# A change to a kernel

A Trainium2 kernel in Tile. Each change is traced through the code before it is run; then its result is given, and at the end why.

## The inputs

From the reference program:

~~~python
D_MODEL = 1024
BATCH = 1
SEQ = 256
DEPTH = 2
GRID_W = 64
CTX_LEN = 256
RMS_EPS = 1e-6
ROPE_BASE = 10000.0
N_MOD = 6
RET_HEADS = 4
RET_DK = 64
RET_DV = 128
RET_CHUNK = 128
CONV_WIDTH = 512
MLA_HEADS = 8
MLA_Q_RANK = 384
MLA_KV_RANK = 256
MLA_NOPE = 64
MLA_ROPE = 32
MLA_V = 64
ATTN_BLOCK = 128
N_BRANCH = 3
N_EXPERTS = 16
N_GROUPS = 4
EXPERTS_PER_GROUP = N_EXPERTS // N_GROUPS
TOP_K = 2
D_EXPERT = 512
IN_SIZES = (RET_HEADS * RET_DK, RET_HEADS * RET_DK, RET_HEADS * RET_DV, RET_HEADS * RET_DV,
            CONV_WIDTH, CONV_WIDTH, CONV_WIDTH, MLA_Q_RANK, MLA_KV_RANK, MLA_ROPE, N_BRANCH * D_MODEL)
IN_COLS = sum(IN_SIZES)
kernel_name = "hybrid_retention_conv_mla_moe_dit"
_drawn_inputs = setup_inputs
def setup_inputs(seed: int = 0) -> dict:
    key = jax.random.key(seed)
    ks = jax.random.split(key, 32)
    f32 = jnp.float32
    def nrm(k, shape, scale):
        return jax.random.normal(k, shape, f32) * scale
    base_decay = jnp.log(2.0 ** (5.0 + jnp.arange(RET_HEADS, dtype=f32)) - 1.0)
    return {
        'x': nrm(ks[0], (BATCH, SEQ, D_MODEL), 1.0),
        'c': nrm(ks[1], (BATCH, D_MODEL), 1.0),
        'ctx': nrm(ks[2], (BATCH, CTX_LEN, D_MODEL), 1.0),
        'c_ctx': nrm(ks[3], (D_MODEL,), 1.0),
        'w_ada': nrm(ks[4], (DEPTH, D_MODEL, N_MOD * D_MODEL), 0.5 * D_MODEL ** -0.5),
        'b_ada': nrm(ks[5], (DEPTH, N_MOD * D_MODEL), 0.02),
        'norm1': 1.0 + nrm(ks[6], (DEPTH, D_MODEL), 0.05),
        'norm2': 1.0 + nrm(ks[7], (DEPTH, D_MODEL), 0.05),
        'w_in': nrm(ks[8], (DEPTH, D_MODEL, IN_COLS), D_MODEL ** -0.5),
        'ret_decay': base_decay[None, None, :] + nrm(ks[9], (DEPTH, 2, RET_HEADS), 0.1),
        'ret_gn': 1.0 + nrm(ks[10], (DEPTH, RET_HEADS * RET_DV), 0.05),
        'w_ret_o': nrm(ks[11], (DEPTH, RET_HEADS * RET_DV, D_MODEL), (RET_HEADS * RET_DV) ** -0.5),
        'conv_w': nrm(ks[12], (DEPTH, CONV_WIDTH, 3), 3.0 ** -0.5),
        'w_conv_o': nrm(ks[13], (DEPTH, CONV_WIDTH, D_MODEL), CONV_WIDTH ** -0.5),
        'mla_q_norm': 1.0 + nrm(ks[14], (DEPTH, MLA_Q_RANK), 0.05),
        'w_uq': nrm(ks[15], (DEPTH, MLA_Q_RANK, MLA_HEADS * (MLA_NOPE + MLA_ROPE)), MLA_Q_RANK ** -0.5),
        'mla_kv_norm': 1.0 + nrm(ks[16], (DEPTH, MLA_KV_RANK), 0.05),
        'w_ukv': nrm(ks[17], (DEPTH, MLA_KV_RANK, MLA_HEADS * (MLA_NOPE + MLA_V)), MLA_KV_RANK ** -0.5),
        'w_mla_o': nrm(ks[18], (DEPTH, MLA_HEADS * MLA_V, D_MODEL), (MLA_HEADS * MLA_V) ** -0.5),
        'w_out': nrm(ks[19], (DEPTH, D_MODEL, D_MODEL), D_MODEL ** -0.5),
        'w_router': nrm(ks[20], (D_MODEL, N_EXPERTS), D_MODEL ** -0.5),
        'router_bias': nrm(ks[21], (N_EXPERTS,), 0.01),
        'w1': nrm(ks[22], (DEPTH, N_EXPERTS, D_MODEL, D_EXPERT), D_MODEL ** -0.5),
        'w3': nrm(ks[23], (DEPTH, N_EXPERTS, D_MODEL, D_EXPERT), D_MODEL ** -0.5),
        'w2': nrm(ks[24], (DEPTH, N_EXPERTS, D_EXPERT, D_MODEL), D_EXPERT ** -0.5),
        'final_norm': 1.0 + nrm(ks[25], (D_MODEL,), 0.05),
    }
def setup_inputs(seed=0):
    import zlib
    import numpy as np
    out = dict(_drawn_inputs(seed))
    spreads = {}
    factors = {'ret_gn': 3.972, 'mla_q_norm': 8.0, 'mla_kv_norm': 4.624}
    for name, (base, spread) in spreads.items():
        noise = np.random.default_rng([zlib.crc32(name.encode()), seed]).standard_normal(out[name].shape)
        drawn = base * np.exp(spread * noise) if base else spread * noise
        out[name] = __import__('jax').numpy.asarray(drawn.astype(out[name].dtype))
    for name, factor in factors.items():
        out[name] = (out[name] * factor).astype(out[name].dtype)
    return out
~~~

## The kernel

This version passes the check below. Parts that the changes do not touch are left out, as marked.

~~~python
import math
from contextlib import ExitStack, nullcontext
import numpy as np
import concourse.bass as bass
import concourse.tile as tile
from concourse import mybir
from concourse._compat import with_exitstack
F32 = mybir.dt.float32
F32R = mybir.dt.float32r
F16 = mybir.dt.float16
I32 = mybir.dt.int32
AF = mybir.ActivationFunctionType
ALU = mybir.AluOpType
AX = mybir.AxisListType
P = 128
D = 1024
KD = D // P
L = 256
NTOK = 2 * L
GRID_W = 64
DEPTH = 2
NE = 16
NG = 4
DE = 512
CAP = 112
LAST = 2
GP_MIX = (0, 4)
GP_MOE = (6, 6)
EPS = 1e-6
MLA_H = 8
MLA_SCALE = (64 + 32) ** -0.5
C_Q, C_K, C_V, C_PG, C_PB, C_PC, C_PX = 0, 256, 512, 1024, 1536, 2048, 2560
C_PQ, C_PKV, C_PKR, C_GATE = 3072, 3456, 3712, 3744
_CW = [("ident", 128), ("perm_r", 128), ("perm_m", 128), ("ones", 128), ("cos_r", 256), ("sin_r", 256),
       ("cos_m", 256), ("sin_m", 256), ("delta", 384),
       ("tri", 128), ("iota", 128), ("iota512", 512), ("tokid", 4), ("ew", 16), ("gw", 4), ("ecap", 16), ("low", 16)]
_CO = {}
# ... lines 38 to 41 left out
CWIDTH = _off
C_MOE = _CO["tri"][0]
def _consts():
    c = np.zeros((P, CWIDTH), np.float32)
    def put(name, v):
        o, w = _CO[name]
        c[:, o:o + w] = v
# ... lines 49 to 62 left out
    def inv(half):
        return (f32(10000.0) ** (-np.arange(half, dtype=f32) / f32(half))).astype(f32)
# ... lines 65 to 85 left out
def tile_hybrid(ctx, tc, x, c, ctxt, c_ctx, w_ada, b_ada, norm1, norm2, w_in, ret_decay, ret_gn, w_ret_o,
# ... lines 87 to 89 left out
    PS = bass.MemoryType.PSUM
    V, A, G, TE = nc.vector, nc.scalar, nc.gpsimd, nc.tensor
    def pool(name, side="left", space=None):
        kw = dict(name=name, bufs=1, reuse_waits="tile")
        if space is None:
            kw["side"] = side
        else:
            kw["space"] = space
        return tc.tile_pool(**kw)
    base = ctx.enter_context(pool("base"))
    uid = [0]
    def nm(s):
        uid[0] += 1
        return f"{s}_{uid[0]}"
    def small(tag, shape, bufs=2, dt=F32):
        return base.tile(shape, dt, name=nm(tag), tag="s_" + tag, bufs=bufs)
    cst = base.tile([P, C_MOE], F32, name="cst")
    cmoe = [None]
    def C(name):
        o, w = _CO[name]
        return cst[:, o:o + w] if o < C_MOE else cmoe[0][:, o - C_MOE:o - C_MOE + w]
    ident = C("ident")
    cols = base.tile([P, 18], F32, name="cols")
    convc = base.tile([P, 3, 8], F32, name="convc")
    sC = base.tile([P, KD, 32], F32, name="sC")
    lg = base.tile([P, 16], F32, name="lg")
    wr = base.tile([P, KD, NE], F32, name="wr")
    rb = base.tile([P, NE], F32, name="rb")
    mfeat = base.tile([P, DEPTH, 2, KD, 2], F32, name="mfeat")
    modd = [tc.dram_tile([2, 6 * D], F32, name=f"modd{l}") for l in range(DEPTH)]
    h2d = tc.dram_tile([NTOK, D], F32, name="h2d")
    yd = tc.dram_tile([1 + NE * CAP, D], F32, name="yd")
    psa = ctx.enter_context(pool("psa", space=PS))
    def run(gen):
        try:
            while True:
                next(gen)
        except StopIteration as e:
            return e.value
    def interleave(ga, ta, gb, tb):
        pa = pb = 0.0
        live = [True, True]
# ... lines 132 to 141 left out
    def mm3(ps, wp, xp, first, last):
        TE.matmul(ps, wp[0], xp[0], start=first, stop=False)
        TE.matmul(ps, wp[0], xp[1], start=False, stop=False)
        TE.matmul(ps, wp[1], xp[0], start=False, stop=last)
    def rstd_of(dst, ssq, n, x_, t_, act=False):
        V.tensor_scalar(x_, ssq, n * EPS, None, op0=ALU.add)
        V.tensor_scalar(dst.bitcast(I32), x_.bitcast(I32), -0.5, float(0x5F3759DF), op0=ALU.mult, op1=ALU.add)
        for s_ in (3.0, 12.0, 768.0):
            if act:
                A.activation(t_, dst, AF.Square)
                V.tensor_tensor(t_, t_, x_, op=ALU.mult)
            else:
                V.scalar_tensor_tensor(t_, dst, x_, dst, op0=ALU.mult, op1=ALU.mult)
            V.scalar_tensor_tensor(dst, t_, s_, dst, op0=ALU.subtract, op1=ALU.mult)
    def rstd_scale(n):
        return -math.sqrt(n) / 8192.0
    def row_rstd(src, scratch):
        ss = small("ss", [P, 4])
        A.activation(scratch, src, AF.Square, accum_out=ss[:, 0:1])
        rstd_of(ss[:, 1:2], ss[:, 0:1], D, ss[:, 2:3], ss[:, 3:4])
        return ss[:, 1:2]
    ROW_SCALE = rstd_scale(D)
    def hi_lo(hi, lo, src):
        A.copy(hi, src)
        V.tensor_tensor(lo, src, hi.bitcast(F32), op=ALU.subtract)
    def col(l, name):
        o, n = {"gn": (0, 4), "qn": (4, 3), "kvn": (7, 2)}[name]
        return cols[:, 9 * l + o:9 * l + o + n]
    class Ada:
        def __init__(self, l, b, pool, bufs, tps, alloc):
            self.l, self.b, self.pool, self.bufs, self.tps, self.alloc = l, b, pool, bufs, tps, alloc
            self.ps = None
            self.w = {}
# ... lines 175 to 189 left out
        def load(self, k):
            l, b = self.l, self.b
            w = self.pool.tile([P, 2048], F32, name=nm("adaw"), tag="adaw", bufs=self.bufs)
            nc.sync.dma_start(w, w_ada[l, k * P:(k + 1) * P, b * 2048:(b + 1) * 2048])
            self.w[k] = w
        def step(self, k):
# ... lines 196 to 198 left out
            if k == 0:
                self.ps = psa.tile([P, 512], F32, name=nm("psa"), tag="psa")
# ... lines 201 to 208 left out
        def finish(self):
            l, b = self.l, self.b
            m = self.bias[0]
            V.tensor_tensor(m, self.ps, m, op=ALU.add)
            if b != 1:
                q = slice(64, 128) if b == 0 else slice(0, 64)
                V.scalar_tensor_tensor(m[q, :], m[q, :], 1.0, self.bias[1][q, :], op0=ALU.add, op1=ALU.mult)
            if b == 0:
                pt = self.tps()
                for j in range(4):
                    TE.transpose(pt[:, j * P:(j + 1) * P], m[:, j * P:(j + 1) * P], ident)
                tv = pt.rearrange("p (j g r) -> p j g r", g=4, r=32)
                for n in range(2):
                    for kk in range(2):
                        V.tensor_copy(mfeat[:, l, n, 4 * kk:4 * kk + 4, :], tv[:, :, 2 * n + kk, 0:2])
            else:
                for g in range(4):
                    nc.gpsimd.dma_start(modd[l][:, b * 2048 + g * 512:b * 2048 + (g + 1) * 512],
                                        m[32 * g:32 * g + 2, :])
    def mod_row(pl, l, n, s, tag, bufs, queue=nc.sync):
        t = pl.tile([P, D], F32, name=nm("mr"), tag=tag, bufs=bufs)
        queue.dma_start(t, modd[l][s, n * D:(n + 1) * D].partition_broadcast(P))
        return t
    resid = None
    for l in range(DEPTH):
        T0 = 0 if l == 0 else 2
        NTT = 4 - T0
        q0 = T0 * P
        NQ = NTOK - q0
        streams = [(0, 0, L), (1, L, L)] if l == 0 else [(1, 0, L)]
        NS = len(streams)
# ... lines 240 to 245 left out
        def ps_tile():
            return pp.tile([P, 512], F32, name=nm("ps"), tag="ps", bufs=7)
        NT2 = 5 if l == 0 else 6
        def t2():
            return mx.tile([P, 512], F32, name=nm("t2"), tag="t2", bufs=NT2)
        NRAW, NHL = (3, 3) if l == 0 else (4, 3)
        turn_no = [0]
        def low_engine(every):
            turn_no[0] += 1
            return G if every and turn_no[0] % every == 0 else V
        def load(src, kt, n, heads=None, alt=None):
            raw = mx.tile([P, 1024], F32, name=nm("wraw"), tag="wraw", bufs=NRAW)
            if alt is None:
                hi = mx.tile([P, 1024], F32R, name=nm("whi"), tag="whi", bufs=NHL)
                lo = mx.tile([P, 1024], F32R, name=nm("wlo"), tag="wlo", bufs=NHL)
# ... lines 261 to 269 left out
            else:
                c_, cut = heads
                H = n // c_
# ... lines 273 to 281 left out
        def fill(n=1):
            for _ in range(n):
                if todo:
                    a, k = todo.pop(0)
                    a.step(k)
        hh = hx.tile([P, KD, NTOK], F32R, name=f"hh{l}", tag="hh")
        hl = hx.tile([P, KD, NTOK], F32R, name=f"hl{l}", tag="hl")
        mT, mh = [], []
        def modulate(src, k, s, n=1):
            hf = t2()
            hv = hf[:, :n * L].rearrange("p (a n) -> p a n", n=L)
            for a in range(n):
                V.tensor_scalar(hv[:, a, :], src[:, a, :], mfeat[:, l, 1, k + a, s:s + 1],
                                mfeat[:, l, 0, k + a, s:s + 1], op0=ALU.mult, op1=ALU.add)
            ks, cs = slice(k, k + n), slice(s * L, s * L + L)
            rounded.append(A.copy(hh[:, ks, cs], hv).ins)
            modulated.append(V.tensor_tensor(hl[:, ks, cs], hv, hh[:, ks, cs].bitcast(F32), op=ALU.subtract).ins)
        rounded, modulated = [], []
        if l == 0:
            xin = base.tile([P, 4, D], F32, name="xin", tag="resid")
            xT = base.tile([P, KD, 2 * L], F32, name="xT", tag="zz")
            cr = ma.tile([16, P], F32, name="cr", tag="cr")
            rows = ma.tile([18, P], F32, name="rows")
            convr = ma.tile([8, 384], F32, name="convr")
# ... lines 306 to 321 left out
            zrow = ma.tile([8, P], F32, name="zrow")
# ... lines 323 to 354 left out
            for t in range(4):
                sq = ma.tile([P, D], F32, name=nm("sq"), tag="sq")
# ... lines 357 to 375 left out
        else:
            def norm1_g(s):
                xn = ma.tile([P, 2, D], F32, name=nm("xn"), tag="qT")
                with ExitStack() as behind:
# ... lines 380 to 382 left out
                    for t in range(2):
                        sq = ma.tile([P, D], F32, name=nm("sq"), tag="kt")
# ... lines 385 to 395 left out
            for tg, n, b in (("pe", 512, 3), ("sc", 4 * L, 2), ("vv", 2048, 1), ("u", 516, 1), ("bh", 1536, 1)):
                ma.tile([P, n], F32, name=nm("first"), tag=tg, bufs=b)
            run(norm1_g(1))
            context = (None for _ in ())
        def proj_g(c0, n=P, t0=q0, t1=NTOK):
            wp = load(w_in[l, :, c0:c0 + n], KD, n)
            ps = ps_tile()
            for k in range(KD):
                mm3(ps[:n, :t1 - t0], (wp[0][:, k, :], wp[1][:, k, :]),
                    (hh[:, k, t0:t1], hl[:, k, t0:t1]), k == 0, k == KD - 1)
                if k % 3 == 2:
                    yield 9 * 0.42 * (t1 - t0)
            fill()
            yield 6 * 0.42 * (t1 - t0)
            return ps
        def proj(*a, **k):
            return run(proj_g(*a, **k))
        def merge_g(br, w_o, yh, yl):
            wp = None
            for o in range(KD):
# ... lines 416 to 425 left out
                if br == 1:
                    mT.append(mx.tile([P, NQ], F32, name=nm("mT"), tag="mT", bufs=KD))
                    V.scalar_tensor_tensor(mT[o], th[:, :NQ], 1.0, ps[:, :NQ], op0=ALU.add, op1=ALU.mult)
                else:
# ... lines 430 to 432 left out
                    else:
                        V.tensor_tensor(th[:, :NQ], mT[o], th[:, :NQ], op=ALU.add)
                        mh.append(mx.tile([P, NQ], F32R, name=nm("mh"), tag="mT", bufs=KD))
# ... lines 436 to 439 left out
        T_MERGE = 8 * 36 * 0.42 * NQ
        if l == 0:
            def branch_tile(name, tag):
                t = base.tile([P, 2, 4, NQ], F32R, name=f"{name}{l}", tag=tag)
                return t[:, 0], t[:, 1]
        else:
            bt = []
            def branch_tile(name, tag):
                if not bt:
                    bt.append(base.tile([P, 2, 2, 4, NQ], F32R, name="bt", tag="zz"))
                i = 0 if tag == "resid" else 1
                return bt[0][:, i, 0], bt[0][:, i, 1]
        for j in range(4):
# ... lines 453 to 458 left out
            u = ma.tile([P, 2, L + 2], F32, name=nm("u"), tag="u")
# ... lines 460 to 481 left out
        qT = ma.tile([P, 2, NTOK], F32, name=f"rq{l}", tag="bh")
        kT = ma.tile([P, 2, NTOK], F32, name=f"rk{l}", tag="bl")
        def rot(dst, ps, width, cosT, sinT, perm, rows_=P):
            A.copy(dst, ps[:rows_, :width])
            lt = slice(width - L, width)
            sw = ps_tile()
            TE.matmul(sw[:rows_, :L], C(perm)[:rows_, :rows_], dst[:, lt], start=True, stop=True)
            sn = t2()
            V.tensor_tensor(sn[:rows_, :L], sw[:rows_, :L], sinT[:rows_, :], op=ALU.mult)
            V.tensor_tensor(dst[:, lt], dst[:, lt], cosT[:rows_, :], op=ALU.mult)
            V.tensor_tensor(dst[:, lt], dst[:, lt], sn[:rows_, :L], op=ALU.add)
        for j in range(2):
            ps = proj(C_Q + j * P)
            rot(qT[:, j, :NQ], ps, NQ, cos_r, sin_r, "perm_r")
            ps = proj(C_K + j * P, t0=0)
            rot(kT[:, j, :], ps, NTOK, cos_r, sin_r, "perm_r")
        vr = ma.tile([P, 4, 512], F32, name=f"vr{l}", tag="vv")
        vps = [ps_tile() for _ in range(4)]
# ... lines 500 to 514 left out
        def decay_tables(h):
            E = ma.tile([P, 2, 2, 384], F32, name=nm("E"), tag="kt")
# ... lines 517 to 528 left out
        def retention_g():
            Eh = None
            st = {}
            def scores(h, s, c0, w, kts, half):
                sc = st[h, s]
                sps = ps_tile()
                for a in range(2):
                    kt = kts[2 * half + a]
                    hp = slice(64 * (h % 2), 64 * (h % 2) + 64)
                    TE.matmul(sps[:, a * L:a * L + L], kT[hp, h // 2, kt * P:(kt + 1) * P],
                              qT[hp, h // 2, c0:c0 + w], start=True, stop=True)
                cross = int(s == 1 and half == 0)
                for a in range(2):
                    V.scalar_tensor_tensor(sc[:, 2 * half + a, :], sps[:, a * L:a * L + L], 0.125,
                                           Eh[:, h % 2, cross, P - a * P:P - a * P + L], op0=ALU.mult, op1=ALU.mult)
            def norm(h):
                yps, sq = st.pop(("y", h)), st.pop(("sq", h))
                gps = ps_tile()
                TE.matmul(gps[:, :NQ], C("ones"), sq[:, :NQ], start=True, stop=True)
                rs, r1 = t2(), t2()
                rstd_of(rs[:, :NQ], gps[:, :NQ], 128, r1[:, :NQ], sq[:, :NQ], act=True)
                V.scalar_tensor_tensor(rs[:, :NQ], yps[:, :NQ], col(l, "gn")[:, h:h + 1], rs[:, :NQ],
                                       op0=ALU.mult, op1=ALU.mult)
                av = st.pop(("av", h))
                V.scalar_tensor_tensor(av[:, :NQ], av[:, :NQ], 0.5, rs[:, :NQ], op0=ALU.mult, op1=ALU.mult)
                hi_lo(zh[:, h, :], zl[:, h, :], av[:, :NQ])
            for h in range(4):
# ... lines 556 to 558 left out
                av = ma.tile([P, 512], F32, name=nm("av"), tag="pe", bufs=3)
# ... lines 560 to 562 left out
                for s, c0, w in streams:
                    kts = [0, 1] if s == 0 else [0, 1, 2, 3]
                    st[h, s] = ma.tile([P, 4, L], F32, name=nm("sc"), tag="sc", bufs=2)
# ... lines 566 to 586 left out
        def feat_norm(pss, t0, gcol):
            n, w = len(pss), NTOK - t0
            gps = ps_tile()
            for j in range(n):
# ... lines 591 to 593 left out
            rs, r1, r2 = (ma.tile([P, 512], F32, name=nm("rs"), tag="pe", bufs=3) for _ in range(3))
            rstd_of(rs[:, :w], gps[:, :w], n * P, r1[:, :w], r2[:, :w], act=True)
            th_ = ma.tile([P, n, 512], F32R, name=nm("bh"), tag="bh")
            tl_ = ma.tile([P, n, 512], F32R, name=nm("bl"), tag="bl")
# ... lines 598 to 603 left out
        def mla_projections_g():
# ... lines 605 to 609 left out
            QT = ma.tile([96, MLA_H, NQ], F32, name=f"QT{l}", tag="qT")
            ps = yield from proj_g(C_PKR, n=32, t0=0)
            kr = ma.tile([32, NTOK], F32, name=nm("kr"), tag="u")
            rot(kr, ps, NTOK, cos_m, sin_m, "perm_m", 32)
            yield 430
            wa, wb = (ma.tile([P, 2, 1024], F32R, name=nm("wq"), tag=tg) for tg in ("kt", "vv"))
            alts = [(wa[:, 0, :], wa[:, 1, :]), (wb[:, 0, :], wb[:, 1, :]),
                    [ma.tile([P, 1024], F32R, name=nm("wq"), tag="sc", bufs=2) for _ in range(2)]]
# ... lines 618 to 637 left out
            vm = ma.tile([P, 4, 512], F32, name=f"vm{l}", tag="vv")
            mla.update(QT=QT, kr=kr, kvh=kvh, kvl=kvl, vm=vm)
        def mixers_g():
            yield from retention_g()
            yield from mla_projections_g()
        T_RET = 4 * (24 * 0.42 * NQ + NS * 3 * 850 + 900)
        T_MLP = 3 * 24 * 0.42 * NQ + 3 * 24 * 216 + 54 * 0.42 * NQ + 4000
        interleave(mixers_g(), T_RET + T_MLP, merge_g(1, w_conv_o, ych, ycl), T_MERGE)
        QT, kr, kvh, kvl, vm = (mla[n] for n in ("QT", "kr", "kvh", "kvl", "vm"))
        def keys_values(h):
            wk = load(w_ukv[l, :, h * 128:(h + 4) * 128], 2, 512, (128, 64))
            K_ = ma.tile([96, 4, NTOK], F32, name=nm("KT"), tag="kt")
# ... lines 650 to 669 left out
        def attention_g():
# ... lines 671 to 673 left out
            KT = None
            def probs(u):
# ... lines 676 to 683 left out
                pe = ma.tile([P, 512], F32, name=nm("pe"), tag="pe", bufs=3)
# ... lines 685 to 689 left out
            def turn(u):
# ... lines 691 to 693 left out
                if qt == 0 and h % 2 == 0:
                    if s == 0:
                        st["PT", s] = ma.tile([P, 2, 2, L], F32, name=nm("PT"), tag="sc", bufs=2)
                    else:
                        st["PT", s] = mx.tile([P, 2, 4, L], F32, name=nm("PT"), tag="adaw", bufs=l + 1)
# ... lines 699 to 705 left out
            def output(j, s, c0):
                nk = 2 if s == 0 else 4
                PT = st.pop(("done", j, s))
# ... lines 709 to 721 left out
            KT = yield from keys_values(0)
            for i in range(n + 2):
                if i < n:
                    u = units[i]
                    if u[0] == 4 and u[1] == streams[0][0] and u[3] == 0:
                        KT = yield from keys_values(4)
# ... lines 728 to 742 left out
        cmoe[0] = me.tile([P, CWIDTH - C_MOE], F32, name=nm("cmoe"), tag="cmoe")
# ... lines 744 to 746 left out
        NA, NB = (7, 6) if l == 0 else (5, 6)
# ... lines 748 to 758 left out
        def prefetch(upto):
            while len(raws) < min(upto, len(pieces)):
                i = len(raws)
                src, kt = pieces[i]
                if i % (NA + NB) < NA:
                    raw = me.tile([P, 1024], F32, name=nm("eraw"), tag="eraw", bufs=NA)
                else:
                    raw = mg.tile([P, 1024], F32, name=nm("eraw"), tag="eraw2", bufs=NB)
                nc.sync.dma_start(raw.rearrange("p (k n) -> p k n", k=kt), src.rearrange("(k p) n -> p k n", p=P))
                raws.append(raw)
        def queued(ins):
            return tc.issue_after(ins) if ins is not None else nullcontext()
        def weights(after=(None, None)):
# ... lines 772 to 774 left out
            hi = me2.tile([P, 1024], F32R, name=nm("ehi"), tag="ehi", bufs=NEH)
            lo = me2.tile([P, 1024], F32R, name=nm("elo"), tag="elo", bufs=NEH)
# ... lines 777 to 798 left out
        if l == 0:
            resid = base.tile([P, 4, D], F32, name="resid", tag="resid")
            nc.sync.dma_start(resid[:, 0:2, :], ctxt[0].rearrange("(t p) d -> p t d", p=P))
            nc.sync.dma_start(resid[:, 2:4, :], x[0].rearrange("(t p) d -> p t d", p=P))
        else:
            h2h = me.tile([P, 2, D], F32R, name="h2h", tag="h2h")
            h2l = me.tile([P, 2, D], F32R, name="h2l", tag="h2l")
        h2 = {}
        wo_alt = mx.tile([P, 2, 1024], F32R, name=f"woalt{l}", tag="adaw", bufs=l + 1)
        def update(ps, t, cs):
            T = T0 + t
            tmp = t2()
            V.tensor_tensor(tmp, ps, mrow[2, T // 2][:, cs], op=ALU.mult)
            V.tensor_tensor(resid[:, T, cs], resid[:, T, cs], tmp, op=ALU.add)
        def norm2_rows(t):
            T = T0 + t
            hr = h2[t]
            G.tensor_tensor(hr, resid[:, T, :], mrow[4, T // 2], op=ALU.mult)
            V.scalar_tensor_tensor(hr, hr, rstd2[t], mrow[3, T // 2], op0=ALU.mult, op1=ALU.add)
            nc.gpsimd.dma_start(h2d[t * P:(t + 1) * P, :], hr)
            if l == 1:
                hi_lo(h2h[:, t, :], h2l[:, t, :], hr)
        rows34 = me.tile([32, P], F32, name=nm("rows34"), tag="rows34")
# ... lines 822 to 827 left out
        cols34 = me.tile([P, 2, 2, KD], F32, name=nm("cols34"), tag="cols34")
        V.tensor_copy(cols34.rearrange("p a s k -> p (a s k)"), ps34[:, :32])
        wrs, lc = {}, {}
        for s, _, _ in streams:
            w3_, wrs[s] = (me.tile([P, KD, NE], F32, name=nm("wrs"), tag="wrs", bufs=2 * NS) for _ in range(2))
# ... lines 833 to 836 left out
            lc[s] = me.tile([P, NE], F32, name=nm("lc"), tag="lc", bufs=NS)
# ... lines 838 to 841 left out
        def half_logits(t, half):
            T = T0 + t
            cs = slice(half * 512, half * 512 + 512)
            if half == 0:
                h2[t] = mg.tile([P, D], F32, name=nm("h2"), tag="xe", bufs=2)
# ... lines 847 to 857 left out
        def logits(t):
            ss = small("ss", [P, 4])
            V.tensor_tensor(ss[:, 0:1], ssq2[:, t, 0:1], ssq2[:, t, 1:2], op=ALU.add)
            rstd_of(ss[:, 1:2], ss[:, 0:1], D, ss[:, 2:3], ss[:, 3:4])
            rstd2[t] = ss[:, 1:2]
            lt = small("lt", [P, NE])
            V.scalar_tensor_tensor(lt, lps[0][:, t * NE:(t + 1) * NE], ss[:, 1:2], lc[(T0 + t) // 2],
                                   op0=ALU.mult, op1=ALU.add)
            select(t, lt)
# ... lines 867 to 872 left out
        def first_max(v, n, wname, dst):
            m = small("m", [P, 1], 4)
            e_ = small("e" + wname, [P, n])
            V.tensor_reduce(m, v, axis=AX.X, op=ALU.max)
            V.scalar_tensor_tensor(e_, v, m, C(wname), op0=ALU.is_equal, op1=ALU.mult)
            m = small("m", [P, 1], 4)
            V.tensor_reduce(m, e_, axis=AX.X, op=ALU.max)
            V.tensor_scalar(dst, e_, m, None, op0=ALU.is_equal)
# ... lines 881 to 889 left out
            gs = small("gs", [P, NG])
            V.tensor_reduce(gs, pr, axis=AX.X, op=ALU.max)
            first_max(gs, NG, "gw", og[:, t, :])
            pen = small("pen", [P, NG])
            V.tensor_scalar(pen, og[:, t, :], 1.0, 1e30, op0=ALU.subtract, op1=ALU.mult)
            V.tensor_tensor(b4, b4, pen.unsqueeze(2).to_broadcast([P, NG, 4]), op=ALU.add)
            first_max(bi, NE, "ew", o1[:, t, :])
            V.scalar_tensor_tensor(bi, o1[:, t, :], -2e30, bi, op0=ALU.mult, op1=ALU.add)
            first_max(bi, NE, "ew", o2[:, t, :])
            V.tensor_tensor(sel[:, t, :], o1[:, t, :], o2[:, t, :], op=ALU.add)
            if t + 1 < NTT:
                V.tensor_tensor(cum[:, t + 1, :], cum[:, t, :], sel[:, t, :], op=ALU.add)
                V.tensor_tensor(cumg[:, t + 1, :], cumg[:, t, :], og[:, t, :], op=ALU.add)
        vps = [ps_tile() for _ in range(NTT)]
        for kk in range(4):
            wp = load(w_out[l, 2 * kk * P:(2 * kk + 2) * P, 0:512], 2, 512)
            for t in range(NTT):
                for k2 in range(2):
                    k = 2 * kk + k2
                    tt = slice(t * P, (t + 1) * P)
                    mm3(vps[t], (mh[k][:, tt], ml[k // 4][:, k % 4, tt]), (wp[0][:, k2, :], wp[1][:, k2, :]),
                        k == 0, k == KD - 1)
        for t in range(NTT):
            update(vps[t], t, slice(0, 512))
        wps = [load(w_out[l, 2 * kk * P:(2 * kk + 2) * P, 512:1024], 2, 512,
                    alt=(wo_alt[:, 0, :], wo_alt[:, 1, :]) if kk == 3 else None) for kk in range(4)]
        lps[0] = ps_tile()
        for t in range(NTT + 1):
            if t < NTT:
                ps = ps_tile()
                for k in range(KD):
                    tt = slice(t * P, (t + 1) * P)
                    mm3(ps, (mh[k][:, tt], ml[k // 4][:, k % 4, tt]),
                        (wps[k // 2][0][:, k % 2, :], wps[k // 2][1][:, k % 2, :]), k == 0, k == KD - 1)
                update(ps, t, slice(512, 1024))
                half_logits(t, 0)
            if t > 0:
                half_logits(t - 1, 1)
                logits(t - 1)
                norm2_rows(t - 1)
        stP.close()
        stB.close()
        me2 = stM.enter_context(pool(f"mf{l}"))
        pp = stM.enter_context(pool(f"pm{l}", space=PS))
        NEH = 6 if l == 0 else 4
        def ps_tile():
            return pp.tile([P, 512], F32, name=nm("ps"), tag="ps", bufs=5)
        def ytiles():
            return [pp.tile([P, 512], F32, name=nm("py"), tag="py", bufs=2) for _ in range(2)]
        def et(tag, shape, dt=F32, bufs=1):
            return me2.tile(shape, dt, name=nm(tag), tag=tag, bufs=bufs)
        def sm(tag, *shape, dt=F32):
            return et(tag, [P, NTT] + list(shape), dt)
        def bc(ap, n):
            return ap.unsqueeze(len(ap.shape)).to_broadcast(list(ap.shape) + [n])
        def row(name, n):
            return C(name).unsqueeze(1).to_broadcast([P, NTT, n])
        def positions(sel, cum, n):
            pps = ps_tile()
            TE.matmul(pps[:, :NTT * n], C("tri"), sel, start=True, stop=False)
            TE.matmul(pps[:, :NTT * n], C("ones"), cum, start=False, stop=True)
            flat = "p t e -> p (t e)"
            keep, posm, posn = sm("keep", n), sm("posm", n), sm("posn", n)
            V.scalar_tensor_tensor(keep.rearrange(flat), pps[:, :NTT * n], float(cap), sel.rearrange(flat),
                                   op0=ALU.is_lt, op1=ALU.mult)
            V.scalar_tensor_tensor(posm.rearrange(flat), pps[:, :NTT * n], 1.0, keep.rearrange(flat),
                                   op0=ALU.add, op1=ALU.mult)
            A.copy(posn.rearrange(flat), pps[:, :NTT * n])
            return posn, keep, posm
        sc_, oge = sm("sc_", NE), sm("oge", NE)
        w1_, w2_ = sm("w1_"), sm("w2_")
        def token_gates():
            V.tensor_scalar(sc_, tz, 0.5, 0.5, op0=ALU.mult, op1=ALU.add)
            for ww, oo in ((w1_, o1), (w2_, o2)):
                V.tensor_tensor(oge, oo, sc_, op=ALU.mult)
                V.tensor_reduce(ww, oge, axis=AX.X, op=ALU.add)
            den = sm("den")
            V.tensor_tensor(den, w1_, w2_, op=ALU.add)
            V.reciprocal(den, den)
            V.tensor_tensor(w1_, w1_, den, op=ALU.mult)
            V.tensor_tensor(w2_, w2_, den, op=ALU.mult)
        def up(x):
            ps = ps_tile()
            for kk in range(4):
                wp = weights()
                for k2 in range(2):
                    k = 2 * kk + k2
                    mm3(ps[:cap, :], (x[0][:, k, :], x[1][:, k, :]), (wp[0][:, k2, :], wp[1][:, k2, :]),
                        k == 0, k == KD - 1)
            return ps
        def act(p1, p3, gate):
            th = et("eth", [P, 512], bufs=2)
            A.activation(th[:cap, :], p1[:cap, :], AF.Tanh, scale=0.5)
            V.scalar_tensor_tensor(th[:cap, :], th[:cap, :], 1.0, p1[:cap, :], op0=ALU.add, op1=ALU.mult)
            V.scalar_tensor_tensor(th[:cap, :], th[:cap, :], gate, p3[:cap, :], op0=ALU.mult, op1=ALU.mult)
            return th
        def down(th, yps, first, last):
            tp = ps_tile()
            for j in range(4):
                TE.transpose(tp[:, j * cap:(j + 1) * cap], th[:cap, j * P:(j + 1) * P], ident[:cap, :cap])
            if l == 0:
                gh, gl = (et(tg, [P, 4, cap], F32R, 2) for tg in ("gh", "gl"))
            else:
                gg = mg.tile([P, 2, 4, cap], F32R, name=nm("gg"), tag="xe", bufs=2)
                gh, gl = gg[:, 0], gg[:, 1]
            tv = tp[:, :4 * cap].rearrange("p (j n) -> p j n", n=cap)
            split = (A.activation(gh, tv, AF.Copy, scale=0.5).ins,
                     V.scalar_tensor_tensor(gl, tv, 0.5, gh.bitcast(F32), op0=ALU.mult, op1=ALU.subtract).ins)
            for k in range(4):
                wp = weights(split if used[0] >= len(pieces) - 4 else (None, None))
                for half in range(2):
                    cs = slice(half * 512, half * 512 + 512)
                    mm3(yps[half][:cap, :], (gh[:, k, :], gl[:, k, :]), (wp[0][:, 0, cs], wp[1][:, 0, cs]),
                        first and k == 0, last and k == 3)
        def gates(dst):
            V.tensor_tensor(dst, o1, bc(w1_, NE), op=ALU.mult)
            V.tensor_tensor(oge, o2, bc(w2_, NE), op=ALU.mult)
            V.tensor_tensor(dst, dst, oge, op=ALU.add)
        def overflow(sel_, keep_, n):
            ov = sm("ov", n)
            V.tensor_tensor(ov, sel_, keep_, op=ALU.subtract)
            cnt = et("cnt", [P, 1])
            V.tensor_reduce(cnt, ov.rearrange("p t n -> p (t n)"), axis=AX.X, op=ALU.add)
            cp = ps_tile()
            TE.matmul(cp[:1, :1], cnt, C("ones")[:, 0:1], start=True, stop=True)
            ci = et("ci", [1, 1], I32)
            V.tensor_copy(ci, cp[:1, :1])
            return ov, ci
        def beyond(ci, gov):
            flag = nc.values_load(ci[0:1, 0:1], min_val=0, max_val=2 * NTOK)
            with tc.If(flag > 0):
                with tc.For_i(0, NE) as e:
                    for t in range(NTT):
                        T = T0 + t
                        hr = me.tile([P, D], F32, name=nm("hr"), tag="eraw", bufs=NA)
                        nc.scalar.dma_start(hr, h2d[t * P:(t + 1) * P, :])
                        xT = me.tile([P, KD, P], F32, name=nm("xT"), tag="eraw", bufs=NA)
                        for half in range(2):
                            tp = ps_tile()
                            for j in range(4):
                                k = 4 * half + j
                                TE.transpose(tp[:, j * P:(j + 1) * P], hr[:, k * P:(k + 1) * P], ident)
                            V.tensor_copy(xT[:, 4 * half:4 * half + 4, :], tp.rearrange("p (j n) -> p j n", n=P))
                        hps = []
                        for w in (w1, w3):
                            ps = ps_tile()
                            for kk in range(4):
                                raw = me.tile([P, 2, 512], F32, name=nm("eraw"), tag="eraw", bufs=NA)
                                src = w[l, bass.ds(e, 1), 2 * kk * P:(2 * kk + 2) * P, :]
                                nc.sync.dma_start(raw, src.rearrange("o (k p) n -> p (o k) n", p=P))
                                for k2 in range(2):
                                    k = 2 * kk + k2
                                    TE.matmul(ps, xT[:, k, :], raw[:, k2, :], start=(k == 0), stop=(k == KD - 1))
                            hps.append(ps)
                        th = et("eth", [P, 512], bufs=2)
                        A.activation(th, hps[0], AF.Tanh, scale=0.5)
                        V.scalar_tensor_tensor(th, th, 1.0, hps[0], op0=ALU.add, op1=ALU.mult)
                        V.scalar_tensor_tensor(th, th, gov[:, t, 0:1], hps[1], op0=ALU.mult, op1=ALU.mult)
                        tp = ps_tile()
                        for j in range(4):
                            TE.transpose(tp[:, j * P:(j + 1) * P], th[:, j * P:(j + 1) * P], ident)
                        gT = et("eth", [P, 512], bufs=2)
                        V.tensor_scalar(gT, tp, 0.5, None, op0=ALU.mult)
                        yps = ytiles()
                        for k in range(4):
                            raw = me.tile([P, 1024], F32, name=nm("eraw"), tag="eraw", bufs=NA)
                            src = w2[l, bass.ds(e, 1), k * P:(k + 1) * P, :]
                            nc.sync.dma_start(raw, src.rearrange("o p n -> p (o n)"))
                            for half in range(2):
                                TE.matmul(yps[half], gT[:, k * P:(k + 1) * P], raw[:, half * 512:half * 512 + 512],
                                          start=(k == 0), stop=(k == 3))
                        for half in range(2):
                            cs = slice(half * 512, half * 512 + 512)
                            f = et("eth", [P, 512], bufs=2)
                            V.tensor_tensor(f, yps[half], mrow[5, T // 2][:, cs], op=ALU.mult)
                            V.tensor_tensor(resid[:, T, cs], resid[:, T, cs], f, op=ALU.add)
                    gsh = sm("gsh", NE - 1)
                    V.tensor_copy(gsh, gov[:, :, 1:NE])
                    V.tensor_copy(gov[:, :, 0:NE - 1], gsh)
        if l == 0:
            posn, keep, posm = positions(sel, cum, NE)
            tok16 = et("tok16", [P, 4], F16)
            V.tensor_copy(tok16, C("tokid"))
            xes, xhl = {}, {}
            gt = et("gt", [P, NTT, NE + 1])
            gsl, ohT, ygs = {}, {}, {}
            def slot_gates(e):
                gp = ps_tile()
                for t in range(NTT):
                    oh32 = et("oh32", [P, cap], F32, 4)
                    V.tensor_scalar(oh32, C("iota")[:, :cap], posm[:, t, e:e + 1], None, op0=ALU.is_equal)
                    TE.matmul(gp[:cap, :NE + 1], oh32, gt[:, t, :], start=(t == 0), stop=(t == NTT - 1))
                gsl[e] = et("gsl", [P, NE + 1], F32, 3)
                V.tensor_copy(gsl[e][:cap, :], gp[:cap, :NE + 1])
                if e >= NE - LAST:
                    ohT[e] = et("ohT", [P, L], F32R, 2)
                    V.tensor_scalar(ohT[e][:cap, :], C("iota512")[:cap, L:], gsl[e][:cap, NE:NE + 1], None,
                                    op0=ALU.is_equal)
            def fetch(e, early=False):
                si = et("si", [P, 1], I32, 4)
                if early:
                    ip = ps_tile()
                    for t in range(NTT):
                        oh16 = et("oh16", [P, cap], F16, 4)
                        V.tensor_scalar(oh16, C("iota")[:, :cap], posm[:, t, e:e + 1], None, op0=ALU.is_equal)
                        TE.matmul(ip[:cap, 0:1], oh16, tok16[:, t:t + 1], start=(t == 0), stop=(t == NTT - 1))
                    routed.append(V.tensor_copy(si[:cap, :], ip[:cap, 0:1]).ins)
                else:
                    slot_gates(e)
                    V.tensor_scalar(si[:cap, :], gsl[e][:cap, NE:NE + 1], 1.0, 0.0, op0=ALU.subtract, op1=ALU.max)
                xe = mg.tile([P, D], F32, name=nm("xe"), tag="xe", bufs=2)
                nc.gpsimd.indirect_dma_start(out=xe[:cap, :], out_offset=None, in_=h2d[:, :],
                                             in_offset=bass.IndirectOffsetOnAxis(ap=si[:cap, 0:1], axis=0))
                xes[e] = xe
            def turn_x(e):
                xe = xes.pop(e)
                xh = me.tile([P, KD, cap], F32R, name=nm("xh"), tag="mr4", bufs=NS)
                xl = me.tile([P, KD, cap], F32R, name=nm("xl"), tag="mr3", bufs=NS)
                for half in range(2):
                    tp = ps_tile()
                    for j in range(4):
                        k = 4 * half + j
                        TE.transpose(tp[:, j * cap:(j + 1) * cap], xe[:cap, k * P:(k + 1) * P], ident[:cap, :cap])
                    tv = tp[:, :4 * cap].rearrange("p (j n) -> p j n", n=cap)
                    ks = slice(4 * half, 4 * half + 4)
                    hi_lo(xh[:, ks, :], xl[:, ks, :], tv)
                xhl[e] = (xh, xl)
            def finish(e, th):
                yps = ytiles()
                down(th, yps, True, True)
                if e < NE - LAST:
                    ys = me.tile([P, 2, 512], F32, name=nm("ys"), tag="mr2", bufs=NS)
                else:
                    if e == NE - LAST:
                        yg = base.tile([P, LAST, 2, 2, 512], F32R, name="yg", tag="zz")
                        ygs.update({NE - LAST + i: yg[:, i] for i in range(LAST)})
                    for half in range(2):
                        f = et("eth", [P, 512], bufs=2)
                        V.tensor_tensor(f[:cap, :], yps[half][:cap, :], mrow[5, 1][:cap, half * 512:half * 512 + 512],
                                        op=ALU.mult)
                        hi_lo(ygs[e][:cap, 0, half, :], ygs[e][:cap, 1, half, :], f[:cap, :])
                    ys = mg.tile([P, 2, 512], F32, name=nm("ys"), tag="eraw2", bufs=NB)
                for half in range(2):
                    A.copy(ys[:cap, half, :], yps[half][:cap, :])
                nc.scalar.dma_start(yd[1 + e * cap:1 + (e + 1) * cap, :], ys[:cap].rearrange("p a n -> p (a n)"))
            got = {}
            def collect(t):
                f, f2 = (mg.tile([P, D], F32, name=nm("f"), tag="xe", bufs=2) if tg == "xe" else
                         me.tile([P, D], F32, name=nm("f"), tag=tg, bufs=NS)
                         for tg in (("mr4", "mr3"), ("mr2", "mr2"), ("xe", "mr2"), ("xe", "mr2"))[t])
                for ff, i in ((f, 0), (f2, 1)):
                    nc.gpsimd.indirect_dma_start(out=ff, out_offset=None,
                                                 in_=yd[:1 + (NE - (LAST if t >= 2 else 0)) * cap, :],
                                                 in_offset=bass.IndirectOffsetOnAxis(ap=idx[i][:, t:t + 1], axis=0))
                got[t] = f, f2
            def add_up(t):
                T = T0 + t
                f, f2 = got.pop(t)
                G.tensor_tensor(f, f, f2, op=ALU.add)
                G.tensor_tensor(f, f, mrow[5, T // 2], op=ALU.mult)
                G.tensor_tensor(resid[:, T, :], resid[:, T, :], f, op=ALU.add)
            def from_experts(T):
                for half in range(2):
                    cs = slice(half * 512, half * 512 + 512)
                    fp = ps_tile()
                    for e in range(NE - LAST, NE):
                        for i in range(2):
                            TE.matmul(fp, ohT[e][:cap, (T - 2) * P:(T - 1) * P], ygs[e][:cap, i, half, :],
                                      start=(e == NE - LAST and i == 0), stop=(e == NE - 1 and i == 1))
                    V.tensor_tensor(resid[:, T, cs], resid[:, T, cs], fp, op=ALU.add)
            fetch(0, True)
            fetch(1, True)
            turn_x(0)
            th = None
            idx = []
            for e in range(NE):
                xc = xhl.pop(e)
                p1 = up(xc)
                if e == 0:
                    token_gates()
                    gates(gt[:, :, :NE])
                    for t in range(NTT):
                        V.tensor_scalar(gt[:, t, NE:NE + 1], C("tokid")[:, t:t + 1], 1.0, None, op0=ALU.add)
                    slot_gates(0)
                    slot_gates(1)
                    kl = sm("kl", NE)
                    V.tensor_copy(kl[:, 0:2, :], keep[:, 0:2, :])
                    V.tensor_tensor(kl[:, 2:4, :], keep[:, 2:4, :], C("low").unsqueeze(1).to_broadcast([P, 2, NE]),
                                    op=ALU.mult)
                    V.tensor_tensor(posn, posn, row("ecap", NE), op=ALU.add)
                    for i, oo in enumerate((o1, o2)):
                        rw, ii = sm(f"rw{i}"), sm(f"ii{i}", dt=I32)
                        V.tensor_tensor(oge, oo, kl, op=ALU.mult)
                        V.tensor_tensor(oge, oge, posn, op=ALU.mult)
                        V.tensor_reduce(rw, oge, axis=AX.X, op=ALU.add)
                        V.tensor_copy(ii, rw)
                        idx.append(ii)
                    gov, ci = overflow(sel, keep, NE)
                    V.tensor_tensor(gov, gov, gt[:, :, :NE], op=ALU.mult)
                if e + 2 < NE:
                    fetch(e + 2)
                if e == NE - 1:
                    for s, tg in ((1, "mr4"), (0, "mr3")):
                        mrow[5, s] = mod_row(me, l, 5, s, tg, NS, nc.scalar)
                if e > 0:
                    finish(e - 1, th)
                p3 = up(xc)
                th = act(p1, p3, gsl[e][:cap, e:e + 1])
                if e + 1 < NE:
                    turn_x(e + 1)
                if e == NE - LAST:
                    collect(2)
                    collect(3)
            add_up(2)
            add_up(3)
            finish(NE - 1, th)
            beyond(ci, gov)
            for T in (2, 3):
                from_experts(T)
            for t in range(2):
                collect(t)
                add_up(t)
        else:
            posn, keep, posm = positions(og, cumg, NG)
            oh = et("ohr", [P, NTT, NG, P], F32R)
            for t in range(NTT):
                for g in range(NG):
                    ins = V.tensor_scalar(oh[:, t, g, :], C("iota"), posm[:, t, g:g + 1], None, op0=ALU.is_equal)
            routed.append(ins.ins)
            xh = et("xgh", [P, KD, 512], F32R)
            xl = et("xgl", [P, KD, 512], F32R)
            for k in range(KD):
                xp = ps_tile()
                for t in range(NTT):
                    for i, hx in enumerate((h2h, h2l)):
                        TE.matmul(xp, hx[:, t, k * P:(k + 1) * P], oh[:, t].rearrange("p g n -> p (g n)"),
                                  start=(t == 0 and i == 0), stop=(t == NTT - 1 and i == 1))
                hi_lo(xh[:, k, :], xl[:, k, :], xp)
            gsl = et("gsl", [P, NG, NE + 1])
            ohT = et("ohT", [P, NG, NTT * P], F32R)
            def slot_gates():
                token_gates()
                gt = et("gt", [P, NTT, NE + 1])
                gates(gt[:, :, :NE])
                for t in range(NTT):
                    V.tensor_scalar(gt[:, t, NE:NE + 1], C("tokid")[:, t:t + 1], 1.0, None, op0=ALU.add)
                for g in range(NG):
                    gp = ps_tile()
                    for t in range(NTT):
                        TE.matmul(gp[:, :NE + 1], oh[:, t, g, :].bitcast(F32), gt[:, t, :],
                                  start=(t == 0), stop=(t == NTT - 1))
                    V.tensor_copy(gsl[:, g, :], gp[:, :NE + 1])
                    V.tensor_scalar(ohT[:, g, :], C("iota512")[:, :NTT * P], gsl[:, g, NE:NE + 1], None, op0=ALU.is_equal)
                ov, ci = overflow(og, keep, NG)
                gov = sm("gov", NE)
                V.tensor_tensor(gov.rearrange("p t (g e) -> p t g e", g=NG),
                                gt[:, :, :NE].rearrange("p t (g e) -> p t g e", g=NG), bc(ov, 4), op=ALU.mult)
                return ci, gov
            ygs = []
            yps = None
            def finish(e, th):
                nonlocal_y = ygs
                g, i = divmod(e, 4)
                if i == 0:
                    cur[0] = ytiles()
                down(th, cur[0], i == 0, i == 3)
                if i == 3:
                    if g < 2:
                        yg = me.tile([P, 2, 2, 512], F32R, name=nm("yg"), tag="h2h" if g == 0 else "h2l")
                    else:
                        if g == 2:
                            yg23 = base.tile([P, 2, 2, 2, 512], F32R, name="yg23", tag="zz")
                            cur[1] = yg23
                        yg = cur[1][:, g - 2]
                    for half in range(2):
                        hi_lo(yg[:, 0, half, :], yg[:, 1, half, :], cur[0][half])
                    nonlocal_y.append(yg)
            cur = [None, None]
            mrow[5, 1] = mod_row(me, l, 5, 1, "mr2", NS)
            th = None
            for e in range(NE):
                g = e // 4
                gs_ = slice(g * P, (g + 1) * P)
                xc = (xh[:, :, gs_], xl[:, :, gs_])
                p1 = up(xc)
                if e > 0:
                    finish(e - 1, th)
                if e == 0:
                    ci, gov = slot_gates()
                p3 = up(xc)
                th = act(p1, p3, gsl[:, g, e:e + 1])
            finish(NE - 1, th)
            for t in range(NTT):
                T = T0 + t
                for half in range(2):
                    cs = slice(half * 512, half * 512 + 512)
                    fp = ps_tile()
                    for g in range(NG):
                        for i in range(2):
                            TE.matmul(fp, ohT[:, g, t * P:(t + 1) * P], ygs[g][:, i, half, :],
                                      start=(g == 0 and i == 0), stop=(g == NG - 1 and i == 1))
                    f = et("eth", [P, 512], bufs=2)
                    V.tensor_tensor(f, fp, mrow[5, T // 2][:, cs], op=ALU.mult)
                    V.tensor_tensor(resid[:, T, cs], resid[:, T, cs], f, op=ALU.add)
            beyond(ci, gov)
            fn = me.tile([P, D], F32, name="fn", tag="mr3", bufs=NS)
            nc.sync.dma_start(fn, final_norm.partition_broadcast(P))
            G.tensor_scalar(fn, fn, ROW_SCALE, None, op0=ALU.mult)
            for t in range(2):
                hr = mg.tile([P, D], F32, name=nm("hr"), tag="eraw2", bufs=NB)
                rs = row_rstd(resid[:, 2 + t, :], hr)
                V.scalar_tensor_tensor(hr, resid[:, 2 + t, :], rs, fn, op0=ALU.mult, op1=ALU.mult)
                nc.sync.dma_start(out[0, t * P:(t + 1) * P, :], hr)
        stM.close()
_INS = ['x', 'c', 'ctx', 'c_ctx', 'w_ada', 'b_ada', 'norm1', 'norm2', 'w_in', 'ret_decay', 'ret_gn', 'w_ret_o',
        'conv_w', 'w_conv_o', 'mla_q_norm', 'w_uq', 'mla_kv_norm', 'w_ukv', 'w_mla_o', 'w_out',
        'w_router', 'router_bias', 'w1', 'w3', 'w2', 'final_norm']
_OUTS = [((1, 256, 1024), 'float32')]
def kernel(**inputs):
    import concourse.bacc as _bacc
    from concourse.bass_utils import run_bass_kernel_spmd as _run
    nc = _bacc.Bacc("TRN2", target_bir_lowering=False, num_devices=1)
    arrays, args = {}, []
    for name in _INS + ["consts"]:
        a = _consts() if name == "consts" else np.ascontiguousarray(inputs[name])
        arrays[f"in_{name}_dram"] = a
        args.append(nc.dram_tensor(f"in_{name}_dram", a.shape, mybir.dt.from_np(a.dtype), kind="ExternalInput").ap())
    for i, (shape, dtype) in enumerate(_OUTS):
        args.append(nc.dram_tensor(f"out_{i}_dram", shape, mybir.dt.from_np(np.dtype(dtype)),
                                   kind="ExternalOutput").ap())
    with tile.TileContext(nc) as tc:
        tile_hybrid(tc, *args)
    r = _run(nc, [arrays], core_ids=[0])
    return r.results[0]["out_0_dram"]
~~~

## The check

Each version is built for the chip and then run in the instruction-level simulator with its race detector on. The run must end, and the outputs must be finite and agree with the reference within bounds. A version can fail by a data race, a semaphore race, a deadlock, NaN or inf, wrong values, a read of memory that it has not written, or a refusal by the build. The simulator fills memory that was never written with NaN and refuses most reads of bytes that still belong to an earlier tile. Tile gives a tile its slot at its first write; tiles of one tag take their slots in the order in which the code first writes them, while other ready work may be reordered; a deadlock over slots is found when the kernel is built. The race detector takes semaphore waits and drains, with what follows from them, as order. Queue order serves between TensorE's matmuls and transposes, except in the row-tile case below; on another engine it does not order a compute instruction's write after an earlier compute instruction's read, whatever the distance. It also counts as data races, when nothing orders them, two engines on one PSUM bank and 32-partition quadrant, reads included; two matmuls from different row tiles of one tiling mode into one bank and quadrant; and two Pool instructions in which different Q7 cores both read or both write the same 16 partitions, the cores being counted from each operand's start partition. A wait on an engine's compute instruction covers its earlier compute instructions. Most reads of SBUF or PSUM bytes last written under another tensor's name are refused, padding included.

## Change 1, to the kernel above

~~~diff
--- before.py
+++ after.py
@@ -1015,8 +1015,9 @@
             ci = et("ci", [1, 1], I32)
             V.tensor_copy(ci, cp[:1, :1])
             return ov, ci
-        def beyond(ci, gov):
-            flag = nc.values_load(ci[0:1, 0:1], min_val=0, max_val=2 * NTOK)
+        def beyond_flag(ci):
+            return nc.values_load(ci[0:1, 0:1], min_val=0, max_val=2 * NTOK)
+        def beyond(flag, gov):
             with tc.If(flag > 0):
                 with tc.For_i(0, NE) as e:
                     for t in range(NTT):
@@ -1131,6 +1132,8 @@
                     ys = mg.tile([P, 2, 512], F32, name=nm("ys"), tag="eraw2", bufs=NB)
                 for half in range(2):
                     A.copy(ys[:cap, half, :], yps[half][:cap, :])
+                if e == NE - 1:
+                    beyond(flag, gov)
                 nc.scalar.dma_start(yd[1 + e * cap:1 + (e + 1) * cap, :], ys[:cap].rearrange("p a n -> p (a n)"))
             got = {}
             def collect(t):
@@ -1197,13 +1200,14 @@
                 th = act(p1, p3, gsl[e][:cap, e:e + 1])
                 if e + 1 < NE:
                     turn_x(e + 1)
+                if e == NE - 2:
+                    flag = beyond_flag(ci)
                 if e == NE - LAST:
                     collect(2)
                     collect(3)
             add_up(2)
             add_up(3)
             finish(NE - 1, th)
-            beyond(ci, gov)
             for T in (2, 3):
                 from_experts(T)
             for t in range(2):
@@ -1278,7 +1282,10 @@
                     ci, gov = slot_gates()
                 p3 = up(xc)
                 th = act(p1, p3, gsl[:, g, e:e + 1])
+                if e == NE - 2:
+                    flag = beyond_flag(ci)
             finish(NE - 1, th)
+            beyond(flag, gov)
             for t in range(NTT):
                 T = T0 + t
                 for half in range(2):
@@ -1291,7 +1298,6 @@
                     f = et("eth", [P, 512], bufs=2)
                     V.tensor_tensor(f, fp, mrow[5, T // 2][:, cs], op=ALU.mult)
                     V.tensor_tensor(resid[:, T, cs], resid[:, T, cs], f, op=ALU.add)
-            beyond(ci, gov)
             fn = me.tile([P, D], F32, name="fn", tag="mr3", bufs=NS)
             nc.sync.dma_start(fn, final_norm.partition_broadcast(P))
             G.tensor_scalar(fn, fn, ROW_SCALE, None, op0=ALU.mult)
~~~

### Trace

1. Hunks in the diff's order.
 - a. `beyond` is split: `beyond_flag(ci)` does the `values_load`, and `beyond(flag, gov)` holds the `tc.If`. Touches `ci` and a register value.
 - b. Layer 0 `finish`: at `e == NE - 1`, `beyond(flag, gov)` sits between the copies into `ys` and the DMA of `ys` to `yd`. Touches `ys` (mg, tag `eraw2`), `yd`, `resid`, `eraw`, `eth`, `ps`, `py`.
 - c. Layer 0 loop: the flag is read at `e == 14`, after `turn_x(15)` and before `collect(2)`. The old call after `finish(NE - 1, th)` is removed.
 - d. Layer 1 loop: the flag is read at `e == 14`, and `beyond(flag, gov)` runs right after `finish(NE - 1, th)`.
 - e. Layer 1: the old call after the `fp` loop is removed, so `beyond` now precedes the `resid` additions.

2. Hunk a, names. Can `finish` in layer 0 meet an unbound `flag` or `gov`? Both are locals of `tile_hybrid`, and `finish` reads them through its closure. Calls made within the loop are `finish(e - 1, th)` for e = 1 to 15, so their arguments run from 0 to 14 and the test `e == NE - 1` is false in each. Argument 15 comes only from `finish(NE - 1, th)` after the loop. By then e = 14 has run `flag = beyond_flag(ci)` and e = 0 has run `gov, ci = overflow(sel, keep, NE)`. `beyond` takes both as parameters. One call per layer results, as before.

3. Hunk a, value of the flag. Who writes `ci`, and can it change between the load and the branch? `V.tensor_copy(ci, cp[:1, :1])` in `overflow` is its only writer, run once per layer at e = 0 (in layer 1 through `slot_gates`). The tag `ci` has one buffer in `me2`, and `overflow` is called once per layer. The read at e = 14 therefore follows a completed dependency on that VectorE write and sees the same count. The loop body shifts `gov`, not `ci`. After the read the slot may be released, but no later tile uses that tag in the layer.

4. Does the register survive from e = 14 to the branch? The code obtains a value from `values_load` and uses it in `tc.If(flag > 0)`; between them lie one full expert turn, DMAs and `finish(15)`. No printed line rewrites that value, and register allocation belongs to the layer under Tile. The branch tests the value that the load gives, so the load cannot fall behind it. The unit of the load needs no tile slot, and its only wait is on an instruction 14 experts back, so no cycle can form through it.

5. Hunk b, the tiles around the branch. Before it for e = 15: `down` fills both `py` tiles; each half has a VectorE multiply into `f`, `hi_lo` into `ygs[15]`, then `A.copy(ys[:cap, half, :], yps[half][:cap, :])`. So the last readers of both `py` slots and of both `eth` slots are traced before the branch.
 Inside: `ytiles()` wants two `py` slots, `ps_tile()` five `ps` slots, `eth` two. Does any slot have its last reader behind the branch, which would block the branch for ever? The only tile of `finish` still open is `ys`, in `eraw2` of `mg`. `beyond` uses `eraw` of `me`, another tag. No slot cycle.

6. `eraw` in layer 0: is any weight tile still unread? `down(th, yps, True, True)` of expert 15 is the last consumer of weights and stands above the branch; `weights` is partly left out, but its place relative to `beyond` does not change.

7. `ys` across the branch. The ScalarE copies write 112 rows of it before, and `nc.scalar.dma_start(yd[1 + e * cap:...], ys[:cap]...)` reads it after. Is that read ordered after the copies? Same-engine issue order does not suffice for a DMA, but Tile records the write and read of `ys` and emits the wait. The inner loop has a full barrier with drain and semaphore reset at its back edge; the language handles waits that cross it, as it must for `ygs` and `ohT`, written before and read by `from_experts` after. Nothing in `beyond` writes `ys` or `yd`.

8. `yd` readers. For e = 15 the rows written are 1 + 15·112 = 1681 to 1792. `collect(2)` and `collect(3)` were traced at e = 14 and read `yd[:1 + 14 * 112]`, rows 0 to 1568: disjoint. `collect(0)` and `collect(1)` read all 1793 rows and are traced after `finish` returns, hence after the moved DMA. Tile tracks the DRAM tile's write before those reads, and the DMA is still issued unconditionally, because the `with tc.If` closes inside `beyond`.

9. Layer 0 operands of `beyond`. `mrow[5, 0]` and `mrow[5, 1]` are loaded at e = 15 above the branch. `resid` has GpSimd additions from `add_up(2)` and `add_up(3)` before it and VectorE additions from `from_experts` after it: the same relative order as before. `gov` was multiplied by the gates at e = 0.

10. Hunk d, layer 1. At the new place `finish(15)` has done `hi_lo(yg...)` from `cur[0]`, so both `py` tiles are read. The last `th` was read by the transposes of `down`. `mrow[5, 1]` was loaded before the loop, and T = 2, 3 give T // 2 = 1. `gov` and `gt` come from `slot_gates` at e = 0. Tiles that live across: `ohT`, `ygs[0..3]` in `h2h`, `h2l` and `zz`, `mrow[5, 1]`, `resid`; none uses the tags `eraw`, `eth`, `ps`, `py`.

11. Hunks d and e, what now follows. The `fp` loop takes `ps` and `eth` slots after the branch, where it used them before. Could it read stale bytes when the branch is not taken? Each `fp` begins with `start=(g == 0 and i == 0)` over 512 columns on 128 partitions, and each `f` is fully written before `resid` reads it. When the branch is taken, the releases of its inner tiles precede these first writes. The Trainium skill's page on PSUM says that a first matmul clears the bank's written bits, so leftover data there is overwritten.

12. Order of sums. `resid` now gets the overflow terms before the expert terms in layer 1. Both are fp32 additions of the same values; the difference is rounding only. `row_rstd` and the output still follow both. `fn` (tag `mr3`) still follows the branch.

13. Weighing. No step leaves a fault. The riskiest new access is the DMA of `ys` behind the conditional block; it closes by the tracked write `A.copy(ys[:cap, half, :], ...)`, and by `collect(0)` being traced later. The second risk is the long-lived flag, closed by the single writer of `ci`. What remains is builder behaviour around a register value held across an expert turn, which no printed line shows as faulty. The forecast is that the version passes.

Verdict before the run: it passes the check (chance of passing: 86 in 100).

### Result

The version passed the check.

## Why change 1 passed

A near version deadlocked:

~~~text
DeadlockException: Deadlock detected!
Tile hr_1786_8043 (needed by I-8030, BassTileConditionalBlock from kernel.py::1021) is waiting for a slot of tag 'eraw' of pool 'me0' (bufs=7); only 1 of that tag's slots is held (by eraw_1736_7806), but this control-flow block can't start until as many are free as its body uses.
If the tiles on a line above must be live at the same time, raise bufs= for their tag or give some of them another tag.
  line 1325, in kernel: with tile.TileContext(nc) as tc:
~~~

From that version to this one:

~~~diff
--- before.py
+++ after.py
@@ -1133,4 +1133,6 @@
                 for half in range(2):
                     A.copy(ys[:cap, half, :], yps[half][:cap, :])
+                if e == NE - 1:
+                    beyond(flag, gov)
                 nc.scalar.dma_start(yd[1 + e * cap:1 + (e + 1) * cap, :], ys[:cap].rearrange("p a n -> p (a n)"))
             got = {}
@@ -1206,5 +1208,4 @@
             add_up(2)
             add_up(3)
-            beyond(flag, gov)
             finish(NE - 1, th)
             for T in (2, 3):
@@ -1284,6 +1285,6 @@
                 if e == NE - 2:
                     flag = beyond_flag(ci)
+            finish(NE - 1, th)
             beyond(flag, gov)
-            finish(NE - 1, th)
             for t in range(NTT):
                 T = T0 + t
~~~

The risky place is where the conditional block stands relative to the last reads of weight tiles. Its body asks for tiles of tag `eraw`, as `hr`, `xT` and `raw`, and the message states the rule: the block "can't start until as many are free as its body uses". In layer 0 the readers of expert 15's last weights are in `down(th, yps, True, True)`, called from `finish(NE - 1, th)`. This version calls `beyond(flag, gov)` inside `finish`, below `down` and the `A.copy` lines, so those `eraw` tiles can be released before the block.

The near version has `beyond(flag, gov)` above `finish(NE - 1, th)`. Its message names pool `me0`, `bufs=7`, and one slot held by `eraw_1736_7806`, likely a w2 piece already prefetched for that `down`. Its reader is queued by `weights(split ...)` behind `split`, which reads `tp`, a `ps` tile whose first write has to follow those of the block's `ps` tiles, and the block needs its slot: a cycle found at build. The lines that differ move the call below `down`. Layer 1 had the same order, with `NA` of 5; whether it too would have deadlocked is not run, as layer 0 is reported first. The open `ys` uses `eraw2` of `mg`, so it holds no slot that the block needs.

The trace in hindsight. Step 6 decided it: `down` of expert 15 is the last consumer of weights and stands above the branch; step 5 adds that `ys` uses another tag. Step 6 gave no slot count and named no rule for the block; the message supplies that. Its clause "its place relative to `beyond` does not change" holds for `weights`: its printed calls, in `up` and `down`, stand above the block before and after the change, though in layer 0 the block now precedes the final `yd` DMA. One clause of step 5 is false: `ys` is not the only tile of `finish` still open, since `yg`, whose half `ygs[15]` is written there, is read by `from_experts` after the block. It has tag `zz`, which the block does not use, so the conclusion of step 5 stands. Row numbers recount correctly: 1681 to 1792, 0 to 1568, 1793. Steps 4 and 7 rested on builder behaviour for the held register and for waits across the block; the pass shows no fault in either on the paths that the check's inputs took, and says nothing of a chip. Step 6 also touched the partly omitted `weights`.

To carry over. When a Tile conditional block is moved, list each tag its body allocates and check that earlier tiles of that tag have their last readers above the block, prefetched ones included.
